# A change to a kernel

A Trainium2 kernel in Tile. Each change is traced through the code before it is run; then its result is given, and at the end why.

## The inputs

From the reference program:

~~~python
D_MODEL = 1024
BATCH = 1
SEQ = 1024
DEPTH = 2
DEC_BATCH = 1
DEC_SEQ = 32
PAST_LEN = 256
CHUNK = 64
Q_BLOCK = 128
PLE_DIM = 256
D_FF = 4 * D_MODEL
MLA_HEADS = 8
MLA_NOPE = 64
MLA_ROPE = 32
MLA_V = 64
MLA_Q_LORA = 384
MLA_KV_LORA = 256
MLA_SCALE = (MLA_NOPE + MLA_ROPE) ** -0.5
RET_HEADS = 8
RET_DK = 32
RET_DV = 64
D_MIX = MLA_HEADS * MLA_V + RET_HEADS * RET_DV
ROPE_THETA = 10000.0
EPS = 1e-6
NEG = -1e30
IN_SPLITS = (MLA_Q_LORA, MLA_KV_LORA, MLA_ROPE, RET_HEADS * RET_DK, RET_HEADS * RET_DK,
             RET_HEADS * RET_DV, RET_HEADS * RET_DV)
D_IN = sum(IN_SPLITS)
kernel_name = "hybrid_mla_retention_streaming_step"
_drawn_inputs = setup_inputs
def setup_inputs(seed: int = 0) -> dict:
    key = jax.random.key(seed)
    ks = jax.random.split(key, 24)
    f32 = jnp.float32
    def nrm(k, shape, scale=1.0):
        return jax.random.normal(k, shape, f32) * scale
    def gain(k, shape):
        return 1.0 + 0.05 * jax.random.normal(k, shape, f32)
    return {
        'x_prompt': nrm(ks[0], (BATCH, SEQ, D_MODEL)),
        'x_sample': nrm(ks[1], (DEC_BATCH, DEC_SEQ, D_MODEL)),
        'cache_ckv': nrm(ks[2], (DEPTH, DEC_BATCH, PAST_LEN, MLA_KV_LORA)),
        'cache_krope': nrm(ks[3], (DEPTH, DEC_BATCH, PAST_LEN, MLA_ROPE)),
        'state_ret': nrm(ks[4], (DEPTH, DEC_BATCH, RET_HEADS, RET_DK, RET_DV)),
        'p_prompt': nrm(ks[5], (DEPTH, BATCH, SEQ, PLE_DIM)),
        'p_sample': nrm(ks[6], (DEPTH, DEC_BATCH, DEC_SEQ, PLE_DIM)),
        'norm_mix_w': gain(ks[7], (DEPTH, D_MODEL)),
        'w_in': nrm(ks[8], (DEPTH, D_MODEL, D_IN), D_MODEL ** -0.5),
        'q_norm_w': gain(ks[9], (DEPTH, MLA_Q_LORA)),
        'w_uq': nrm(ks[10], (DEPTH, MLA_Q_LORA, MLA_HEADS * (MLA_NOPE + MLA_ROPE)), MLA_Q_LORA ** -0.5),
        'kv_norm_w': gain(ks[11], (DEPTH, MLA_KV_LORA)),
        'w_ukv': nrm(ks[12], (DEPTH, MLA_KV_LORA, MLA_HEADS * (MLA_NOPE + MLA_V)), MLA_KV_LORA ** -0.5),
        'ret_gn_w': gain(ks[13], (DEPTH, RET_HEADS * RET_DV)),
        'w_out': nrm(ks[14], (DEPTH, D_MIX, D_MODEL), D_MIX ** -0.5),
        'norm_ffn_w': gain(ks[15], (DEPTH, D_MODEL)),
        'w_ff1': nrm(ks[16], (DEPTH, D_MODEL, D_FF), D_MODEL ** -0.5),
        'w_ff2': nrm(ks[17], (DEPTH, D_FF, D_MODEL), D_FF ** -0.5),
        'norm_ple_w': gain(ks[18], (DEPTH, D_MODEL)),
        'w_ple_gate': nrm(ks[19], (DEPTH, D_MODEL, D_MODEL), D_MODEL ** -0.5),
        'w_ple_proj': nrm(ks[20], (DEPTH, PLE_DIM, D_MODEL), PLE_DIM ** -0.5),
        'final_norm_w': gain(ks[21], (D_MODEL,)),
    }
def setup_inputs(seed=0):
    import zlib
    import numpy as np
    out = dict(_drawn_inputs(seed))
    spreads = {}
    factors = {'q_norm_w': 8.0, 'norm_ple_w': 7.07}
    for name, (base, spread) in spreads.items():
        noise = np.random.default_rng([zlib.crc32(name.encode()), seed]).standard_normal(out[name].shape)
        drawn = base * np.exp(spread * noise) if base else spread * noise
        out[name] = __import__('jax').numpy.asarray(drawn.astype(out[name].dtype))
    for name, factor in factors.items():
        out[name] = (out[name] * factor).astype(out[name].dtype)
    return out
~~~

## The kernel

This version passes the check below. Parts that the changes do not touch are left out, as marked.

~~~python
from contextlib import ExitStack
import numpy as np
import concourse.bass as bass
from concourse import mybir
from concourse._compat import with_exitstack
F32 = mybir.dt.float32
F32R = mybir.dt.float32r
I32 = mybir.dt.int32
AF = mybir.ActivationFunctionType
ALU = mybir.AluOpType
AX = mybir.AxisListType
PSUM = bass.MemoryType.PSUM
DRAM = bass.MemoryType.DRAM
DM, SEQ, DEC, PAST, DEPTH = 1024, 1024, 32, 256, 2
T = SEQ + DEC
# ... lines 16 to 22 stand in the diff
GR = [(0, 384), (384, 384), (768, 288)]
TOK = [0, 128, 256, 384, 512, 640, 768, 896, 928]
SHUF = list(range(16, 32)) + list(range(16))
ROWS = 46
C_ID, C_ONE, C_BM, C_HM, C_KRC, C_KRS, C_KD, C_GL, C_QD, C_NV = (
# ... lines 28 to 30 left out
def stream_plan():
    plan = [("rq", m, 1024) for m in range(2)] + [("rk", m, 1024) for m in range(2)]
    for pc in range(4):
# ... lines 34 to 47 stand in the diff
        plan.append(("pg", m, 1024))
    return plan
class Core:
    def __init__(self, ctx, tc, wflat):
        self.tc, self.nc, self.wflat = tc, tc.nc, wflat
        self.sb = ctx.enter_context(tc.tile_pool(name="sb", bufs=1))
        self.psp = ctx.enter_context(tc.tile_pool(name="psp", bufs=1, space=PSUM))
        self.dram = ctx.enter_context(tc.tile_pool(name="dram", bufs=1, space=DRAM))
        self.blocks, off = [], 0
        for _ in range(DEPTH):
            for kind, _, n in stream_plan():
                self.blocks.append((kind, n, off))
                off += 128 * n
        self.n_dma = self.n_split = self.n_taken = self.n_done = 0
# ... lines 62 to 67 stand in the diff
    def row(self, n, dt=F32, w=T):
        return self.sb.tile([128, w], dt, name=self.name(n), tag="row", bufs=ROWS)
    def rrow(self, n, w=T):
        return self.row(n, F32R, w)
    def pair(self, n):
        return self.rrow(n + "h"), self.rrow(n + "l")
# ... lines 74 to 80 stand in the diff
        return self.psp.tile([128, 2, 512], F32, name=self.name(n), tag="ps2", bufs=2)
    def load(self):
        if self.n_dma == len(self.blocks):
            return
        _, n, off = self.blocks[self.n_dma]
# ... lines 86 to 90 left out
    def cut(self):
# ... lines 92 to 94 left out
        hi, lo = self.rrow("wh", n), self.rrow("wl", n)
# ... lines 96 to 103 left out
    def take(self, kind):
        assert self.blocks[self.n_taken][0] == kind
        if self.n_split == self.n_taken:
            self.cut()
        self.n_taken += 1
        return self.hl.pop(self.n_taken - 1)
    def unit(self, ns):
        self.t += ns
        self.pump()
        while True:
            ready = [d for d in self.due if d[0] <= self.t]
            if not ready:
                return
            self.due = [d for d in self.due if d[0] > self.t]
            for d in ready:
                d[1]()
    def later(self, ns, fn):
        self.due.append((self.t + ns, fn))
    def flush(self):
        while self.due:
# ... lines 124 to 126 left out
        self.due.remove(d)
        d[1]()
# ... lines 129 to 137 stand in the diff
                i += 1
    def mul(self, out, a, b):
# ... lines 140 to 148 stand in the diff
            out=lo, in0=src, scalar=w, in1=hi.bitcast(F32), op0=ALU.mult, op1=ALU.subtract)
    def ssq(self, accs, g, src, first):
        gn = GR[g][1]
        if first:
            accs[g] = self.tmp("acc")
            self.nc.scalar.activation(out=accs[g][:, :gn], in_=src, func=AF.Square)
        else:
            q = self.tmp("sq")
            self.nc.scalar.activation(out=q[:, :gn], in_=src, func=AF.Square)
# ... lines 158 to 164 stand in the diff
                        op0=ALU.mult, op1=ALU.add)
        for _ in range(3):
# ... lines 167 to 173 stand in the diff
        def compact():
            ps = self.bank("cp")
            for j, t in enumerate(TOK[3 * g : 3 * g + 3]):
                nc.tensor.matmul(ps[:, j : j + 1], lhsT=acc[:, t - g0 : t - g0 + 128],
                                 rhs=self.ones[:, 0:1], start=True, stop=True)
            x = self.small("x")[:, :3]
            y = self.small("y")[:, :3] if r9 is None else r9[:, 3 * g : 3 * g + 3]
            nc.vector.tensor_scalar(out=x, in0=ps[:, :3], scalar1=1.0 / nfeat, scalar2=EPS,
                                    op0=ALU.mult, op1=ALU.add)
            self.rsqrt(y, x)
            d = self.tmp("dg")
            for j in range(3):
                nc.vector.tensor_scalar(out=d[:, 128 * j : 128 * j + 128], in0=self.ident,
                                        scalar1=y[:, j : j + 1], scalar2=None, op0=ALU.mult)
            self.later(d2, lambda: spread(d))
        def spread(d):
            ps = self.bank("bc")
            for o, i, n in [(0, 0, 128), (128, 128, 128), (256, 256, 128) if g < 2 else (256, 352, 32)]:
                nc.tensor.matmul(ps[:, o : o + n], lhsT=self.ones, rhs=d[:, i : i + n],
                                 start=True, stop=True)
            sink(g, ps[:, : GR[g][1]])
# ... lines 195 to 204 stand in the diff
class Encoder:
    def __init__(self, c, cs, io):
# ... lines 207 to 209 left out
        self.qd = [[c.dram.tile([128, T], F32, name=f"qd{h}_{s}") for s in range(2)] for h in range(HEADS)]
        self.md = [c.dram.tile([4, 128, T], F32, name=f"md{s}") for s in range(2)]
# ... lines 212 to 218 left out
        for g0, gn in GR:
            for k in range(8):
                nc.sync.dma_start(out=self.H[k][:, g0 : g0 + gn], in_=self.x[k][:, g0 : g0 + gn])
        self.A = [c.pair("a") for _ in range(8)]
# ... lines 223 to 225 left out
        for g, (g0, gn) in enumerate(GR):
# ... lines 227 to 242 left out
    def new_norm(self):
        self.bc = self.c.row("bc")
        self.nst = {}
        self.r9 = self.c.sb.tile([128, 9], F32, name=self.c.name("r9"), tag="r9", bufs=2)
    def keep_norm(self, g, ps):
        g0, gn = GR[g]
# ... lines 249 to 254 left out
    def split_next(self, k, g, gain):
        g0, gn = GR[g]
        hi, lo = self.A[k]
        self.c.wsplit(hi[:, g0 : g0 + gn], lo[:, g0 : g0 + gn], self.H[k][:, g0 : g0 + gn], gain)
    def ends(self, g, accs, gains, sink=None):
# ... lines 260 to 263 left out
    def project(self):
        c, nc, cs = self.c, self.nc, self.cs
        v, sc = nc.vector, nc.scalar
        A = self.A
# ... lines 268 to 271 left out
        for kind in ("rq", "rk"):
            rot[kind] = [c.row(kind) for _ in range(2)]
# ... lines 274 to 280 stand in the diff
                    a, b = c.tmp("ra")[:, :gn], c.tmp("rb")[:, :gn]
                    self.scaled(a, ps, g)
                    v.stream_shuffle(out=b, in_=a, mask=SHUF)
                    c.mul(b, b, rope_s[:, g0 : g0 + gn])
                    c.mul(a, a, rope_c[:, g0 : g0 + gn])
                    c.add(rot[kind][m][:, g0 : g0 + gn], a, b)
# ... lines 287 to 292 left out
        krt = c.sb.tile([128, 9, ROPE], F32, name=c.name("krt"), tag="krt", bufs=1)
        self.kry = c.sb.tile([128, 9, ROPE], F32, name=c.name("kry"), tag="kry", bufs=1)
        self.half9 = c.sb.tile([128, 9], F32, name=c.name("half9"), tag="half9", bufs=1)
        v.tensor_scalar(out=self.half9, in0=self.r9, scalar1=0.5, scalar2=None, op0=ALU.mult)
# ... lines 297 to 303 stand in the diff
                for ev in events.pop(u, []):
                    ev()
                u += 1
        assert not events
        self.A = None
        self.queries()
    def token_major(self, pc, rv, gs, gnw, krt=None):
        c, sc, v = self.c, self.nc.scalar, self.nc.vector
# ... lines 312 to 315 left out
        for t, tok in enumerate(TOK):
# ... lines 317 to 322 left out
            half = slice(512 * (t % 2) + 256 * (pc % 2), 512 * (t % 2) + 256 * (pc % 2) + 256)
# ... lines 324 to 336 left out
    def rope_key(self, krt):
        c, v, cs = self.c, self.nc.vector, self.cs
        cos = cs[:, C_KRC : C_KRC + 144].rearrange("p (t j) -> p t j", j=16)
        sin = cs[:, C_KRS : C_KRS + 144].rearrange("p (t j) -> p t j", j=16)
        x1, x2 = krt[:, :, 0:16], krt[:, :, 16:32]
        y = self.kry
        a, b = (c.tmp("k")[:, :144].rearrange("p (t j) -> p t j", j=16) for _ in range(2))
        c.mul(a, x1, cos)
        c.mul(b, x2, sin)
        v.tensor_tensor(out=y[:, :, 0:16], in0=a, in1=b, op=ALU.subtract)
        a, b = (c.tmp("k")[:, :144].rearrange("p (t j) -> p t j", j=16) for _ in range(2))
        c.mul(a, x1, sin)
        c.mul(b, x2, cos)
        c.add(y[:, :, 16:32], a, b)
        self.nc.sync.dma_start(out=self.kr_o[self.layer], in_=y)
        return
        yield
    def retention(self, rq, rk, rv, gs):
        c, nc, cs = self.c, self.nc, self.cs
        v, sc, te = nc.vector, nc.scalar, nc.tensor
        hm = cs[:, C_HM : C_HM + 4]
        bm = cs[:, C_BM : C_BM + 512]
        live = {}
        o = {}
        def state(smp):
            s = c.sb.tile([128, 2, 256], F32, name=c.name("st"), tag="st", bufs=2)
            if smp:
                raw = c.tmp("st0")[:, :128].rearrange("p (b e) -> p b e", b=2)
                nc.sync.dma_start(out=raw, in_=self.st0[self.layer])
                for hf in range(2):
                    c.mul(s[:, hf].rearrange("p (h e) -> p h e", e=64),
                          raw[:, hf].unsqueeze(1).to_broadcast([128, 4, 64]),
# ... lines 369 to 379 stand in the diff
                state(smp)
# ... lines 381 to 395 stand in the diff
            bd = live.pop("bd")
            ps = c.bank2()
# ... lines 398 to 403 stand in the diff
            dec = cs[:, C_KD + 8 * smp : C_KD + 8 * smp + 8]
# ... lines 405 to 427 stand in the diff
            for hf in range(2):
                gl = C_GL + 2 * smp + hf
                v.scalar_tensor_tensor(out=s[:, hf], in0=s[:, hf], scalar=cs[:, gl : gl + 1],
                                       in1=u[:, 256 * hf : 256 * hf + 256], op0=ALU.mult, op1=ALU.add)
            if t >= 7:
                nc.sync.dma_start(out=self.st_o[self.layer, smp], in_=s)
            if t % 2 == 0:
# ... lines 435 to 452 stand in the diff
            ps = c.bank()
            for k in range(4):
                te.transpose(ps[:, 128 * k : 128 * k + 128], oc[:, 128 * k : 128 * k + 128], c.ident)
            c.t += 440
            n, lo = (128, 0) if t < 8 else (32, 96)
            hl = c.rrow("rm", w=8 * n)
            three = [hl[:, 4 * n * s : 4 * n * s + 4 * n].rearrange("p (k n) -> p k n", n=n) for s in range(2)]
# ... lines 460 to 476 stand in the diff
        raw = [c.row("ckv") for _ in range(2)]
        self.CK = [c.pair("ck") for _ in range(2)]
        accs = {}
        def sink(g, ps):
            g0, gn = GR[g]
            for m in range(2):
                r = raw[m][:, g0 : g0 + gn]
                nc.vector.scalar_tensor_tensor(out=r, in0=r, scalar=self.nv(27 + m), in1=ps,
                                               op0=ALU.mult, op1=ALU.mult)
                c.split(self.CK[m][0][:, g0 : g0 + gn], self.CK[m][1][:, g0 : g0 + gn], r)
                if g == 2:
                    nc.sync.dma_start(out=self.ckv_o[self.layer, m], in_=raw[m])
# ... lines 489 to 495 stand in the diff
                r = raw[m][:, g0 : g0 + gn]
                self.scaled(r, ps, g)
                c.ssq(accs, g, r, m == 0)
                if m == 1:
                    c.norm(accs[g], g, KVL, sink)
                yield
    def latent_q(self):
        c, nc = self.c, self.nc
        self.Q = [c.pair("q") for _ in range(3)]
# ... lines 505 to 509 left out
        def sink(g, ps):
            g0, gn = GR[g]
            for e in range(2):
                c.mul(self.rot[e][:, g0 : g0 + gn], self.rot[e][:, g0 : g0 + gn], ps)
# ... lines 514 to 520 stand in the diff
                q = c.tmp("ql")[:, :gn]
                self.scaled(q, ps, g)
                c.ssq(accs, g, q, m == 0)
                c.wsplit(self.Q[m][0][:, g0 : g0 + gn], self.Q[m][1][:, g0 : g0 + gn], q, self.nv(24 + m))
                if m == 2:
                    self.qst[g] = c.norm(accs[g], g, QL, sink)
# ... lines 527 to 549 stand in the diff
        v, te = nc.vector, nc.tensor
        self.K = [c.pair("k") for _ in range(2)]
        ks = [c.rrow("ks", w=576) for _ in range(2)]
        self.KS = [(r[:, :288], r[:, 288:]) for r in ks]
        self.shared = [slice(64, 128), slice(0, 64)]
        self.own = [slice(0, 64), slice(64, 128)]
# ... lines 556 to 566 left out
        for b in range(3):
            ps = c.bank()
            for t in range(4 if b < 2 else 1):
                src = dup[:, 512 * b + 128 * t : 512 * b + 128 * t + 128] if b < 2 else dup8
# ... lines 571 to 580 left out
        c.split(cp[:, :512], cp[:, 512:], raw)
        self.CP = [(cp[:, 256 * k : 256 * k + 256], cp[:, 512 + 256 * k : 768 + 256 * k]) for k in range(2)]
    def keys(self, p):
        c = self.c
        w = self.ukv
        base = 512 + 256 * (p % 2)
# ... lines 587 to 606 stand in the diff
        w = self.ukv
        self.V = [c.pair("v") for _ in range(2)]
        self.VS = (c.rrow("vsh", w=768), c.rrow("vsl", w=768))
        def tile(ps, key):
            c.mm3(ps, [(*key(k), w[0][:, 256 * k : 256 * k + 256], w[1][:, 256 * k : 256 * k + 256])
                       for k in range(2)])
        for b in range(4):
            ps = c.bank()
            for i in range(2):
# ... lines 616 to 632 stand in the diff
        c.ahead = 2
        self.M = []
        items = []
        for h in range(HEADS):
            order = [0, 3, "s", 1, 2] if h < 7 else [0, 2, "s", 1, 3]
            items += [(h, j) for j in order]
        P, PT = {}, {}
        q = {}
        def load_q(h):
            if h < HEADS:
                q[h] = c.pair("qa")
                for s in range(2):
                    nc.gpsimd.dma_start(out=q[h][s], in_=self.qd[h][s])
        load_q(0)
        self.ukv = c.take("ukv")
        self.keys(0)
        self.values()
        for m, (h, j) in enumerate(items + [(None, None)] * 2):
            if h is not None:
                if m % 5 == 0:
                    q.pop(h - 1, None)
                    load_q(h + 1)
                    if h % 2 == 0:
                        if h:
                            if h == 4:
                                vw = self.ukv
                                self.ukv = c.take("ukv")
                            self.keys(h // 2)
                            if h == 4:
                                c.n_done += 1
                        if h == 6:
                            self.load_ret()
                self.K_cur = self.K[h % 2]
                if j == "s":
                    P[m] = [self.score_sample(h, q[h])]
                else:
                    P[m] = [self.score(h, 2 * j, q[h])]
            if m >= 2:
                self.weigh(items[m - 2], PT.pop(m - 2))
                if m == 21:
                    self.values()
            if h is not None and j != "s":
# ... lines 675 to 680 stand in the diff
        self.CK = self.CP = self.K = self.KS = self.V = self.VS = self.ukv = self.M = self.MR = self.PTS = None
        self.K_cur = None
    def load_ret(self):
        c, nc = self.c, self.nc
        self.MR = [c.pair("mr") for _ in range(4)]
# ... lines 686 to 688 left out
    def softmax(self, ps, rows, shape, n, masked):
# ... lines 690 to 693 left out
        nm, s, r = c.small("nm")[rows, 0:1], c.small("s")[rows, 0:1], c.small("r")[rows, 0:1]
        v.tensor_reduce(out=nm, in_=ps, axis=shape, op=ALU.max, negate=True)
        P = c.row("P", w=n) if n > 384 else c.tmp("P", n)
        o = P[rows, :n]
# ... lines 698 to 705 stand in the diff
        k = self.K[h % 2]
        n = 128 * (i + 1)
        nb = 1 if n <= 512 else 2
        w = n // nb
        ps = c.bank2("S")
        qs = [x[:, 128 * i : 128 * i + 128] for x in q]
# ... lines 712 to 716 left out
    def score_sample(self, h, q):
        c = self.c
        ps = c.bank2("S")
        c.mm3(ps[:, 0, :288], [(q[0][:, 928:1056], q[1][:, 928:1056], *self.KS[h % 2])])
        c.unit(370)
        return self.softmax(ps[96:128, 0, :288], slice(96, 128), AX.X, 288, None)
    def turn_weights(self, item, P):
# ... lines 724 to 729 stand in the diff
            ps = c.bank()
# ... lines 731 to 737 stand in the diff
        for b in range(j + 1):
            last = b == j
            ps = c.bank()
            o = 0
            for kb in (2 * b, 2 * b + 1):
                for qt in range(2):
                    if kb <= 2 * j + qt:
# ... lines 745 to 751 stand in the diff
    def weigh(self, item, PT):
        c = self.c
        h, j = item
        p, e = h // 2, h % 2
        s = self.own[e]
        vc = slice(128 * (p % 2), 128 * (p % 2) + 128)
        if len(self.M) == p:
            self.M.append(c.pair("m"))
        M = self.M[p]
        if j == "s":
            if h % 4 != 3:
                return
            pts = self.PTS.rearrange("p (s b n) -> p s b n", s=2, b=3)
            for p in (h // 2 - 1, h // 2):
                ps = c.bank()[:, :64]
                n = slice(64 * (p % 2), 64 * (p % 2) + 64)
                for b in range(3):
                    r = slice(0, 128) if b < 2 else slice(96, 128)
                    v = [x[r, 256 * b + 128 * (p % 2) : 256 * b + 128 * (p % 2) + 128] for x in self.VS]
# ... lines 771 to 777 stand in the diff
        for kb in range(2 * j + 2):
            v = [x[:, 256 * (kb % 4) : 256 * (kb % 4) + 256][:, vc] for x in self.V[kb // 4]]
            pt = PT[kb // 2]
            n = 256 if kb <= 2 * j else 128
# ... lines 782 to 788 stand in the diff
        self.H = [c.row("h") for _ in range(8)]
        for k in range(8):
            nc.sync.dma_start(out=self.H[k], in_=self.hd[k] if self.layer else self.x[k])
        self.new_norm()
# ... lines 793 to 799 stand in the diff
            h = self.H[m][:, g0 : g0 + gn]
            c.add(h, h, ps)
# ... lines 802 to 805 left out
    def eight(self, kind, one):
# ... lines 807 to 810 left out
        ws = [self.c.take(kind) for _ in range(2)]
        for g in range(3):
            for m in (6, 7):
                one(m, g, ws[m - 6])
    def ffn(self):
# ... lines 816 to 826 stand in the diff
                    r = c.tmp("r")[:, :gn]
                    s = c.tmp("s")[:, :gn]
# ... lines 829 to 866 stand in the diff
        for k in range(2):
            raw = c.row("praw")
            nc.sync.dma_start(out=raw, in_=self.p[self.layer, k])
            self.PP.append(c.pair("p"))
            c.wsplit(*self.PP[k], raw, 0.5)
    def ple(self):
        c, nc = self.c, self.nc
        bc, nst = self.bc, self.nst
        last = self.layer == DEPTH - 1
        accs, wp = {}, {}
# ... lines 877 to 883 stand in the diff
            z, u = c.tmp("z")[:, :gn], c.tmp("u")[:, :gn]
# ... lines 885 to 891 stand in the diff
            nc.vector.scalar_tensor_tensor(out=u, in0=z, scalar=1.0, in1=pj, op0=ALU.add, op1=ALU.mult)
            h = self.H[m][:, g0 : g0 + gn]
            c.add(h, h, u)
# ... lines 895 to 908 left out
        ws = [get(6), get(7)]
# ... lines 910 to 912 left out
        self.PP = None
    def finish(self, g, ps):
        c, nc = self.c, self.nc
        g0, gn = GR[g]
# ... lines 917 to 923 left out
def drive(gen):
    for _ in gen:
# ... lines 926 to 928 left out
def tile_encoder(ctx: ExitStack, tc, *aps):
    nc = tc.nc
    io = dict(zip(_IO, aps))
    c = Core(ctx, tc, io.pop("w"))
    cs = c.sb.tile([128, NC], F32, name="cs")
    with tc.manual_schedule():
        nc.sync.dma_start(out=cs, in_=io.pop("cst"))
        c.ident, c.ones = cs[:, C_ID : C_ID + 128], cs[:, C_ONE : C_ONE + 128]
        Encoder(c, cs, io).run()
def blk(w):
    return w.reshape(-1, 128, w.shape[1]).transpose(1, 0, 2).reshape(128, -1)
def tables():
    f = np.float32
    pos = np.concatenate([np.arange(SEQ), PAST + np.arange(DEC)]).astype(f)
    half = ROPE // 2
# ... lines 944 to 963 left out
    own = (i[:, None] // 32 == np.arange(4)[None, :]).astype(float)
    cst[:, C_BM : C_BM + 512] = np.tile(np.repeat(own, 64, 1), (1, 2))
    cst[:, C_HM : C_HM + 4] = own
    tok = np.array(TOK)[:, None] + i[None, :]
# ... lines 968 to 971 left out
    for hf in range(2):
# ... lines 973 to 978 left out
def stream(i):
    out = []
    swap = np.r_[16:32, 0:16]
    for l in range(DEPTH):
# ... lines 983 to 985 left out
        for kind, x, n in stream_plan():
# ... lines 987 to 989 left out
            elif kind == "tm":
                pc, k0, nk, w = x
                b = blk(tm[128 * k0 : 128 * (k0 + nk), 256 * pc : 256 * pc + w])
            elif kind == "uq":
# ... lines 994 to 999 left out
                b = np.concatenate(b, 1)
            elif kind == "ukv":
                kv = w_ukv.reshape(KVL, HEADS, 128)
                vv = kv[:, 4 * x : 4 * x + 4, 64:].reshape(KVL, 256)
                kk = [kv[:, 4 * x + 2 * j : 4 * x + 2 * j + 2, :64].reshape(KVL, 128) for j in range(2)]
                b = np.concatenate([blk(vv), blk(kk[0]), blk(kk[1])], 1)
# ... lines 1006 to 1016 stand in the diff
def layout(i):
    both = lambda a, b: np.concatenate([a, b], -2)
# ... lines 1019 to 1035 left out
def unlay(r):
    y = r["y"].reshape(DM, T).T
    ckv = r["ckv_o"].reshape(DEPTH, KVL, T).transpose(0, 2, 1)
# ... lines 1039 to 1046 left out
    return tuple(np.ascontiguousarray(o) for o in out)
def kernel(**inputs):
# ... lines 1049 to 1053 left out
    aps = {k: nc.dram_tensor(k, a.shape, mybir.dt.from_np(a.dtype), kind="ExternalInput").ap()
           for k, a in arrays.items()}
    for k, shape in _OUTS.items():
        aps[k] = nc.dram_tensor(k, shape, F32, kind="ExternalOutput").ap()
# ... lines 1058 to 1061 left out
~~~

## The check

Each version is built for the chip and then run in the instruction-level simulator with its race detector on. The run must end, and the outputs must be finite and agree with the reference within bounds. A version can fail by a data race, a semaphore race, a deadlock, NaN or inf, wrong values, a read of memory that it has not written, or a refusal by the build. The simulator fills memory that was never written with NaN and refuses most reads of bytes that still belong to an earlier tile. Tile gives a tile its slot at its first write; tiles of one tag take their slots in the order in which the code first writes them, while other ready work may be reordered; a deadlock over slots is found when the kernel is built.

## Change 1, to the kernel above

~~~diff
--- before.py
+++ after.py
@@ -16,7 +16,8 @@
 HEADS, NOPE, ROPE, VD, QL, KVL = 8, 64, 32, 64, 384, 256
 RDK, RDV = 32, 64
 DFF, PLE = 4096, 256
-NCH = DFF // 256
+FCH = 512
+NCH, FT = DFF // FCH, FCH // 128
 SCALE = (NOPE + ROPE) ** -0.5
 EPS = 1e-6
 NEG = -1e30
@@ -34,14 +35,12 @@
         w = 256 if pc < 3 else 288
         ks = [4, 4] if pc < 3 else [3, 3, 2]
         plan += [("tm", (pc, sum(ks[:i]), n, w), n * w) for i, n in enumerate(ks)]
-    plan += [("ckv", m, 1024) for m in range(2)] + [("ql", m, 1024) for m in range(3)]
+    plan += [("ql", m, 1024) for m in range(3)] + [("ckv", m, 1024) for m in range(2)]
     plan += [("uq", b, 768) for b in range(4)] + [("ukv", b, 1024) for b in range(2)]
     plan += [("out", m, 1024) for m in range(8)]
-    plan += [("ff1", m, 1024) for m in range(2)]
     for c in range(NCH):
-        if c + 1 < NCH:
-            plan += [("ff1", 2 * c + 2 + m, 1024) for m in range(2)]
-        plan += [("ff2", (c, b), 1024) for b in range(2)]
+        plan += [("ff1", FT * c + m, 1024) for m in range(FT)]
+        plan += [("ff2", (c, b), 1024) for b in range(4)]
     for m in range(8):
         if m % 4 == 0:
             plan.append(("pp", m // 4, 1024))
@@ -62,6 +61,7 @@
         self.raw, self.hl = {}, {}
         self.ahead, self.n_raw = 4, 2
         self.t, self.due, self.uid = 0.0, [], 0
+        self.pend = []
     def name(self, n):
         self.uid += 1
         return f"{n}_{self.uid}"
@@ -74,7 +74,7 @@
     def tmp(self, n, w=384):
         return self.sb.tile([128, w], F32, name=self.name(n), tag="tmp", bufs=8)
     def small(self, n, w=8):
-        return self.sb.tile([128, w], F32, name=self.name(n), tag="small", bufs=32)
+        return self.sb.tile([128, w], F32, name=self.name(n), tag=f"small{w}", bufs=32 if w == 8 else 2)
     def bank(self, n="ps"):
         return self.psp.tile([128, 512], F32, name=self.name(n), tag="ps", bufs=4)
     def bank2(self, n="ps2"):
@@ -129,9 +129,20 @@
     def need(self, state):
         while not state["done"]:
             self.next_due()
+    def hold(self, out, fn):
+        self.pend.append((out.tensor.name, fn))
+    def tick(self, keep=0):
+        while len(self.pend) > keep:
+            self.pend.pop(0)[1]()
+    def settle(self, *aps):
+        names = {a.tensor.name for a in aps}
+        if any(p[0] in names for p in self.pend):
+            self.tick()
     def mm3(self, ps, terms, start=True, stop=True):
         n = 3 * len(terms)
         i = 0
+        if self.pend:
+            self.settle(*(a for term in terms for a in term))
         for lh, ll, rh, rl in terms:
             for a, b in ((lh, rh), (lh, rl), (ll, rh)):
                 self.nc.tensor.matmul(ps, lhsT=a, rhs=b, start=start and i == 0, stop=stop and i == n - 1)
@@ -140,9 +151,14 @@
         self.nc.vector.tensor_tensor(out=out, in0=a, in1=b, op=ALU.mult)
     def add(self, out, a, b):
         self.nc.vector.tensor_tensor(out=out, in0=a, in1=b, op=ALU.add)
-    def split(self, hi, lo, src):
+    def split(self, hi, lo, src, late=False):
         self.nc.scalar.copy(hi, src)
-        self.nc.vector.tensor_tensor(out=lo, in0=src, in1=hi.bitcast(F32), op=ALU.subtract)
+        def low():
+            self.nc.vector.tensor_tensor(out=lo, in0=src, in1=hi.bitcast(F32), op=ALU.subtract)
+        if late:
+            self.hold(lo, low)
+        else:
+            low()
     def wsplit(self, hi, lo, src, w):
         self.nc.scalar.activation(out=hi, in_=src, func=AF.Copy, scale=w)
         self.nc.vector.scalar_tensor_tensor(
@@ -158,7 +174,7 @@
             self.add(accs[g][:, :gn], accs[g][:, :gn], q[:, :gn])
     def rsqrt(self, y, x):
         v = self.nc.vector
-        t = self.small("nt")[:, : x.shape[1]]
+        t = self.small("nt", max(8, x.shape[1]))[:, : x.shape[1]]
         v.tensor_scalar(out=t.bitcast(I32), in0=x.bitcast(I32), scalar1=1, scalar2=None,
                         op0=ALU.logical_shift_right)
         v.tensor_scalar(out=y.bitcast(I32), in0=t.bitcast(I32), scalar1=-1, scalar2=0x5F3759DF,
@@ -167,7 +183,7 @@
             self.mul(t, y, y)
             v.scalar_tensor_tensor(out=t, in0=t, scalar=-0.5, in1=x, op0=ALU.mult, op1=ALU.mult)
             v.scalar_tensor_tensor(out=y, in0=t, scalar=1.5, in1=y, op0=ALU.add, op1=ALU.mult)
-    def norm(self, acc, g, nfeat, sink, r9=None, d1=1200, d2=2600):
+    def norm(self, acc, g, nfeat, sink, r9=None, d1=3600, d2=3600):
         nc = self.nc
         g0 = GR[g][0]
         state = {"done": False}
@@ -195,10 +211,10 @@
             state["done"] = True
         self.later(d1, compact)
         return state
-    def product(self, w, nk, a, g, evac, stride=128, off=0):
+    def product(self, w, nk, a, g, off=0):
         g0, gn = GR[g]
         ps = self.bank()[:, :gn]
-        cut = [slice(off + stride * k, off + stride * k + 128) for k in range(nk)]
+        cut = [slice(off + 128 * k, off + 128 * k + 128) for k in range(nk)]
         self.mm3(ps, [(w[0][:, cut[k]], w[1][:, cut[k]], a[k][0][:, g0 : g0 + gn], a[k][1][:, g0 : g0 + gn])
                       for k in range(nk)])
         return ps
@@ -274,7 +290,7 @@
             for m in range(2):
                 w = c.take(kind)
                 for g, (g0, gn) in enumerate(GR):
-                    ps = c.product(w, 8, A, g, None)
+                    ps = c.product(w, 8, A, g)
                     if g == 2:
                         c.n_done += 1
                     c.unit(24 * (gn / 2.4 + 3))
@@ -297,7 +313,7 @@
         events = self.retention(rot["rq"], rot["rk"], rv, gs)
         del rot, rv
         dense = [lambda: self.token_major(2, None, gs, gnw, krt), lambda: self.token_major(3, None, gs, gnw, krt),
-                 lambda: self.rope_key(krt), self.latent_kv, self.latent_q]
+                 lambda: self.rope_key(krt), self.latent_q, self.latent_kv]
         u = 0
         for gen in dense:
             for _ in gen():
@@ -369,11 +385,11 @@
                           hm.unsqueeze(2).to_broadcast([128, 4, 64]))
             else:
                 v.memset(s, 0.0)
-            live["s"] = s
+            live["s", smp] = s
         def table(smp):
             d = c.row("dec", w=1024)
             nc.sync.dma_start(out=d, in_=self.dtab[smp])
-            live["d"] = d
+            live["d", smp] = d
         def prep(t):
             smp = int(t == 8)
             if t in (0, 8):
@@ -381,15 +397,13 @@
                 table(smp)
             tok = TOK[t]
             bd = c.row("bd", w=1024)
-            for hf in range(2):
-                q = rq[hf][:, tok : tok + 128]
-                c.mul(bd[:, 512 * hf : 512 * hf + 512].rearrange("p (h n) -> p h n", n=128),
-                      q.unsqueeze(1).to_broadcast([128, 4, 128]),
-                      hm.unsqueeze(2).to_broadcast([128, 4, 128]))
             qd = c.tmp("qd")
             for hf in range(2):
                 off = C_QD + 256 * smp + 128 * hf
                 c.mul(qd[:, 128 * hf : 128 * hf + 128], rq[hf][:, tok : tok + 128], cs[:, off : off + 128])
+            for h in range(8):
+                sc.activation(out=bd[:, 128 * h : 128 * h + 128], in_=rq[h // 4][:, tok : tok + 128],
+                              func=AF.Copy, scale=hm[:, h % 4 : h % 4 + 1])
             live["bd"], live["qd", t] = bd, qd
         def scores(t):
             tok, smp = TOK[t], int(t == 8)
@@ -398,6 +412,7 @@
             kt = c.bank()
             for hf in range(2):
                 te.transpose(kt[:, 128 * hf : 128 * hf + 128], rk[hf][:, tok : tok + 128], c.ident)
+            for hf in range(2):
                 te.matmul(ps[:, hf], lhsT=rk[hf][:, tok : tok + 128], rhs=bd[:, 512 * hf : 512 * hf + 512],
                           start=True, stop=True)
             kd = c.tmp("kd")[:, :256]
@@ -405,23 +420,24 @@
             c.mul(kd.rearrange("p (h d) -> p h d", d=32), kt[:, :256].rearrange("p (h d) -> p h d", d=32),
                   dec.unsqueeze(2).to_broadcast([128, 8, 32]))
             am = c.row("am", w=1024)
-            c.mul(am.rearrange("p (b n) -> p b n", b=2), ps, live["d"].rearrange("p (b n) -> p b n", b=2))
+            for hf in range(2):
+                c.mul(am[:, 512 * hf : 512 * hf + 512], ps[:, hf], live["d", smp][:, 512 * hf : 512 * hf + 512])
             live["kd", t], live["am", t] = kd, am
             c.t += 2000
         def mix(t):
             smp = int(t == 8)
-            am, kd, qd, s = live.pop(("am", t)), live.pop(("kd", t)), live.pop(("qd", t)), live["s"]
+            am, kd, qd, s = live.pop(("am", t)), live.pop(("kd", t)), live.pop(("qd", t)), live["s", smp]
             vt = rv[t // 2][:, 512 * (t % 2) : 512 * (t % 2) + 512]
             po, ss = c.bank(), c.bank()
+            for hf in range(2):
+                te.matmul(ss[:, 256 * hf : 256 * hf + 256], lhsT=kd[:, 128 * hf : 128 * hf + 128],
+                          rhs=vt[:, 256 * hf : 256 * hf + 256], start=True, stop=True)
             for hf in range(2):
                 te.matmul(po[:, 256 * hf : 256 * hf + 256], lhsT=qd[:, 128 * hf : 128 * hf + 128], rhs=s[:, hf],
                           start=True, stop=False)
                 for h in range(4 * hf, 4 * hf + 4):
                     te.matmul(po[:, 64 * h : 64 * h + 64], lhsT=am[:, 128 * h : 128 * h + 128],
                               rhs=vt[:, 64 * h : 64 * h + 64], start=False, stop=h == 4 * hf + 3)
-            for hf in range(2):
-                te.matmul(ss[:, 256 * hf : 256 * hf + 256], lhsT=kd[:, 128 * hf : 128 * hf + 128],
-                          rhs=vt[:, 256 * hf : 256 * hf + 256], start=True, stop=True)
             c.t += 3600
             u = c.row("su", w=512)
             c.mul(u, ss, bm)
@@ -435,18 +451,23 @@
                 o[t // 2] = c.row("o", w=1024)
             oc = o[t // 2][:, 512 * (t % 2) : 512 * (t % 2) + 512]
             o3, p3 = oc.rearrange("p (h e) -> p h e", e=64), po.rearrange("p (h e) -> p h e", e=64)
-            mu, x, r = c.small("mu"), c.small("x"), c.small("r")
+            mu = c.small("mu")
             v.tensor_reduce(out=mu, in_=p3, axis=AX.X, op=ALU.add)
             v.tensor_scalar(out=mu, in0=mu, scalar1=-1.0 / 64, scalar2=None, op0=ALU.mult)
             c.add(o3, p3, mu.unsqueeze(2).to_broadcast([128, 8, 64]))
+        def spread(t):
+            oc = o[t // 2][:, 512 * (t % 2) : 512 * (t % 2) + 512]
             sq = c.row("osq", w=512)
             sc.activation(out=sq, in_=oc, func=AF.Square)
-            v.tensor_reduce(out=x, in_=sq.rearrange("p (h e) -> p h e", e=64), axis=AX.X, op=ALU.add)
+            v.tensor_reduce(out=self.var[:, t], in_=sq.rearrange("p (h e) -> p h e", e=64), axis=AX.X, op=ALU.add)
+        def roots(t0, n):
+            x = self.var[:, t0 : t0 + n].rearrange("p t h -> p (t h)")
             v.tensor_scalar(out=x, in0=x, scalar1=1.0 / 64, scalar2=EPS, op0=ALU.mult, op1=ALU.add)
-            c.rsqrt(r, x)
-            c.mul(o3, o3, r.unsqueeze(2).to_broadcast([128, 8, 64]))
+            c.rsqrt(self.rs[:, t0 : t0 + n].rearrange("p t h -> p (t h)"), x)
         def gate(t):
             half = slice(512 * (t % 2), 512 * (t % 2) + 512)
+            o3 = o[t // 2][:, half].rearrange("p (h e) -> p h e", e=64)
+            c.mul(o3, o3, self.rs[:, t].unsqueeze(2).to_broadcast([128, 8, 64]))
             c.mul(o[t // 2][:, half], o[t // 2][:, half], gs[t // 2][:, half])
         def turn(t):
             oc = o[t // 2][:, 512 * (t % 2) : 512 * (t % 2) + 512]
@@ -460,17 +481,28 @@
             c.split(three[0], three[1], ps.rearrange("p (k n) -> p k n", n=128)[:, :, lo:])
             tok = TOK[t] + lo
             for s in range(2):
-                nc.sync.dma_start(out=self.md[s].rearrange("k p t -> p k t")[:, :, tok : tok + n], in_=three[s].bitcast(F32))
+                nc.sync.dma_start(out=self.md[s].rearrange("k p t -> p k t")[:, :, tok : tok + n],
+                                  in_=three[s].bitcast(F32))
+        self.var = c.sb.tile([128, 9, 8], F32, name=c.name("var"), tag="var", bufs=1)
+        self.rs = c.sb.tile([128, 9, 8], F32, name=c.name("rs"), tag="rs", bufs=1)
         events = {}
+        def at(u, fn, *args):
+            events.setdefault(u, []).append(lambda: fn(*args))
         prep(0)
         for t in range(9):
-            at = [(2 * t, scores), (2 * t + 1, mix)]
+            at(2 * t, scores, t)
+            if t:
+                at(2 * t, spread, t - 1)
             if t < 8:
-                at.append((2 * t + 1, lambda i: prep(i + 1)))
-            g = max(10 + t, 2 * t + 2)
-            at += [(g, gate), (g + 1, turn)]
-            for u, fn in at:
-                events.setdefault(u, []).append(lambda fn=fn, t=t: fn(t))
+                at(2 * t + 1, prep, t + 1)
+            at(2 * t + 1, mix, t)
+        at(10, roots, 0, 4)
+        at(18, spread, 8)
+        at(18, roots, 4, 5)
+        for t in range(9):
+            u = 11 + 2 * t if t < 4 else 14 + t
+            at(u, gate, t)
+            at(u + 1, turn, t)
         return events
     def latent_kv(self):
         c, nc = self.c, self.nc
@@ -489,7 +521,7 @@
         for m in range(2):
             w = c.take("ckv")
             for g, (g0, gn) in enumerate(GR):
-                ps = c.product(w, 8, self.A, g, None)
+                ps = c.product(w, 8, self.A, g)
                 if g == 2:
                     c.n_done += 1
                 c.unit(24 * (gn / 2.4 + 3))
@@ -514,7 +546,7 @@
         for m in range(3):
             w = c.take("ql")
             for g, (g0, gn) in enumerate(GR):
-                ps = c.product(w, 8, self.A, g, None)
+                ps = c.product(w, 8, self.A, g)
                 if g == 2:
                     c.n_done += 1
                 c.unit(24 * (gn / 2.4 + 3))
@@ -527,23 +559,31 @@
                 yield
     def queries(self):
         c, nc = self.c, self.nc
+        qs = {}
+        def store(h):
+            for s, q in enumerate(qs.pop(h)):
+                nc.sync.dma_start(out=self.qd[h][s], in_=q.bitcast(F32))
         for h in range(HEADS):
             if h % 2 == 0:
                 w = c.take("uq")
             q = c.pair("qh")
             for g, (g0, gn) in enumerate(GR):
-                ps = c.product(w, 3, self.Q, g, None, off=384 * (h % 2))
+                ps = c.product(w, 3, self.Q, g, off=384 * (h % 2))
                 if h % 2 == 1 and g == 2:
                     c.n_done += 1
                 c.unit(9 * (gn / 2.4 + 3))
                 z = c.tmp("qz")[:, :gn]
                 c.need(self.qst[g])
                 c.mul(z, ps, self.rot[h % 2][:, g0 : g0 + gn])
-                c.split(q[0][:, g0 : g0 + gn], q[1][:, g0 : g0 + gn], z)
-            for s in range(2):
-                nc.sync.dma_start(out=self.qd[h][s], in_=q[s].bitcast(F32))
+                c.tick()
+                if g == 0 and h:
+                    store(h - 1)
+                c.split(q[0][:, g0 : g0 + gn], q[1][:, g0 : g0 + gn], z, late=True)
+            qs[h] = q
             if h == 1:
                 self.keys_begin()
+        c.tick()
+        store(HEADS - 1)
         self.Q = self.rot = None
     def keys_begin(self):
         c, nc = self.c, self.nc
@@ -587,20 +627,21 @@
         for g in range(4):
             gn = GR[g][1] if g < 3 else PAST
             if g < 3:
-                ps = c.product(w, 2, self.CK, g, None, off=base)
+                ps = c.product(w, 2, self.CK, g, off=base)
             else:
                 ps = c.bank()[:, :PAST]
                 c.mm3(ps, [(w[0][:, base + 128 * k : base + 128 * k + 128],
                             w[1][:, base + 128 * k : base + 128 * k + 128], *self.CP[k]) for k in range(2)])
+            c.tick()
             for e in range(2):
                 s = self.own[e]
                 if g < 2:
-                    c.split(*(k[s, GR[g][0] : GR[g][0] + gn] for k in self.K[e]), ps[s])
+                    c.split(*(k[s, GR[g][0] : GR[g][0] + gn] for k in self.K[e]), ps[s], late=True)
                 elif g == 2:
-                    c.split(*(k[s, 768:1024] for k in self.K[e]), ps[s, 0:256])
-                    c.split(*(k[s, 256:288] for k in self.KS[e]), ps[s, 256:288])
+                    c.split(*(k[s, 768:1024] for k in self.K[e]), ps[s, 0:256], late=True)
+                    c.split(*(k[s, 256:288] for k in self.KS[e]), ps[s, 256:288], late=True)
                 else:
-                    c.split(*(k[s, 0:256] for k in self.KS[e]), ps[s])
+                    c.split(*(k[s, 0:256] for k in self.KS[e]), ps[s], late=True)
             c.unit(6 * (gn / 2.4 + 3))
     def values(self):
         c = self.c
@@ -616,17 +657,18 @@
                 t = 256 * b + 128 * i
                 tile(ps[:, 256 * i : 256 * i + 256],
                      lambda k: (self.CK[k][0][:, t : t + 128], self.CK[k][1][:, t : t + 128]))
+            c.tick()
             o = 512 * (b % 2)
-            c.split(*(x[:, o : o + 512] for x in self.V[b // 2]), ps)
+            c.split(*(x[:, o : o + 512] for x in self.V[b // 2]), ps, late=True)
             c.unit(1300)
         ps = c.bank()
         for i in range(2):
             tile(ps[:, 256 * i : 256 * i + 256],
                  lambda k: tuple(x[:, 128 * i : 128 * i + 128] for x in self.CP[k]))
-        c.split(*(x[:, 0:512] for x in self.VS), ps)
+        c.split(*(x[:, 0:512] for x in self.VS), ps, late=True)
         ps = c.bank()
         tile(ps[:, :256], lambda k: tuple(x[:, 928:1056] for x in self.CK[k]))
-        c.split(*(x[:, 512:768] for x in self.VS), ps[:, :256])
+        c.split(*(x[:, 512:768] for x in self.VS), ps[:, :256], late=True)
         c.unit(2000)
     def attend(self):
         c, nc = self.c, self.nc
@@ -675,6 +717,7 @@
                 P[m].append(self.score(h, 2 * j + 1, q[h]))
             if 1 <= m <= len(items):
                 PT[m - 1] = self.turn_weights(items[m - 1], P.pop(m - 1))
+        c.tick()
         c.n_done += 1
         c.ahead = 4
         self.A = self.M + self.MR
@@ -698,8 +741,11 @@
         if len(ps.shape) == 3:
             o = o.rearrange("p (b n) -> p b n", b=ps.shape[1])
         nc.scalar.activation(out=o, in_=ps, func=AF.Exp, bias=nm, accum_out=s)
-        v.reciprocal(out=r, in_=s)
-        v.tensor_scalar(out=P[rows, :n], in0=P[rows, :n], scalar1=r, scalar2=None, op0=ALU.mult)
+        c.tick()
+        def normal():
+            v.reciprocal(out=r, in_=s)
+            v.tensor_scalar(out=P[rows, :n], in0=P[rows, :n], scalar1=r, scalar2=None, op0=ALU.mult)
+        c.hold(P, normal)
         return P
     def score(self, h, i, q):
         c = self.c
@@ -724,6 +770,7 @@
         c, nc = self.c, self.nc
         te = nc.tensor
         h, j = item
+        c.settle(*P)
         if j == "s":
             if h % 4 == 0:
                 self.PTS = c.rrow("pts", w=768)
@@ -731,7 +778,7 @@
             for b, o in enumerate((0, 128, 160)):
                 te.transpose(ps[:, 32 * b : 32 * b + 32], P[0][96:128, o : o + 128], c.ident[96:128, 96:128])
             to = self.PTS.rearrange("p (s b h n) -> p s b h n", s=2, b=3, h=4)
-            c.split(to[:, 0, :, h % 4], to[:, 1, :, h % 4], ps[:, :96].rearrange("p (b n) -> p b n", b=3))
+            c.split(to[:, 0, :, h % 4], to[:, 1, :, h % 4], ps[:, :96].rearrange("p (b n) -> p b n", b=3), late=True)
             c.unit(330)
             return None
         out = []
@@ -745,7 +792,7 @@
                         te.transpose(ps[:, o : o + 128], P[qt][:, 128 * kb : 128 * kb + 128], c.ident)
                         o += 128
             pt = c.rrow("pt", w=1024)
-            c.split(pt[:, :o], pt[:, 512 : 512 + o], ps[:, :o])
+            c.split(pt[:, :o], pt[:, 512 : 512 + o], ps[:, :o], late=True)
             out.append(pt)
             c.unit(o * 0.85)
         return out
@@ -771,7 +818,7 @@
                     c.mm3(ps, [(*v, pts[r, 0, b, n], pts[r, 1, b, n])], b == 0, b == 2)
                 for e in range(2):
                     c.split(*(x[self.own[e], 1024:1056] for x in self.M[p]),
-                            ps[self.own[e], 32 * e : 32 * e + 32])
+                            ps[self.own[e], 32 * e : 32 * e + 32], late=True)
                 c.unit(960)
             return
         ps = c.bank()[:, :256]
@@ -782,7 +829,7 @@
             o = 256 * (kb % 2)
             c.mm3(ps[:, 256 - n :], [(*v, pt[:, o : o + n], pt[:, 512 + o : 512 + o + n])],
                   kb == 0, kb == 2 * j + 1)
-        c.split(*(x[s, 256 * j : 256 * j + 256] for x in M), ps[s])
+        c.split(*(x[s, 256 * j : 256 * j + 256] for x in M), ps[s], late=True)
         c.unit((2 * j + 2) * 327)
     def out_proj(self):
         c, nc = self.c, self.nc
@@ -793,7 +840,7 @@
         accs = {}
         def one(m, g, w):
             g0, gn = GR[g]
-            ps = c.product(w, 8, self.A, g, None)
+            ps = c.product(w, 8, self.A, g)
             if g == 2:
                 c.n_done += 1
             c.unit(24 * (gn / 2.4 + 3))
@@ -816,11 +863,11 @@
         c, nc = self.c, self.nc
         accs, hid = {}, {}
         def first(i):
-            hid[i] = [c.pair("f") for _ in range(2)]
-            for m in range(2):
+            hid[0] = [c.pair("f") for _ in range(FT)]
+            for m in range(FT):
                 w = c.take("ff1")
                 for g, (g0, gn) in enumerate(GR):
-                    ps = c.product(w, 8, self.A, g, None)
+                    ps = c.product(w, 8, self.A, g)
                     if g == 2:
                         c.n_done += 1
                     c.unit(24 * (gn / 2.4 + 3))
@@ -829,38 +876,35 @@
                     nc.vector.scalar_tensor_tensor(out=r, in0=ps, scalar=0.0, in1=self.rms(g),
                                                    op0=ALU.max, op1=ALU.mult)
                     nc.scalar.activation(out=s, in_=r, func=AF.Square)
-                    c.split(hid[i][m][0][:, g0 : g0 + gn], hid[i][m][1][:, g0 : g0 + gn], s)
+                    c.split(hid[0][m][0][:, g0 : g0 + gn], hid[0][m][1][:, g0 : g0 + gn], s)
         def second(i, m, g, w):
             g0, gn = GR[g]
-            ps = c.product(w, 2, hid[i], g, None, off=256 * (m % 4))
-            c.unit(6 * (gn / 2.4 + 3))
+            ps = c.product(w, FT, hid[0], g, off=512 * (m % 2))
+            c.unit(3 * FT * (gn / 2.4 + 3))
             h = self.H[m][:, g0 : g0 + gn]
             c.add(h, h, ps)
             if i == NCH - 1:
                 self.split_next(m, g, self.nv(16 + m))
                 c.ssq(accs, g, h, m == 0)
-        first(0)
         for i in range(NCH):
-            if i + 1 < NCH:
-                first(i + 1)
-            if i == NCH - 1:
-                self.load_ple()
-            if i < NCH - 1:
-                for b in range(2):
-                    w = c.take("ff2")
-                    for m in range(4 * b, 4 * b + 4):
-                        for g in range(3):
-                            second(i, m, g, w)
-                    c.n_done += 1
-            else:
+            first(i)
+            last = i == NCH - 1
+            for b in range(2 if last else 4):
+                w = c.take("ff2")
+                for m in (2 * b, 2 * b + 1):
+                    for g in range(3):
+                        second(i, m, g, w)
+                c.n_done += 1
+            if last:
                 ws = [c.take("ff2") for _ in range(2)]
                 self.new_norm()
                 for g in range(3):
-                    for m in range(8):
-                        second(i, m, g, ws[m // 4])
+                    for m in range(4, 8):
+                        second(i, m, g, ws[m // 2 - 2])
                     self.nst[g] = c.norm(accs[g], g, DM, self.keep_norm, self.r9)
                 c.n_done += 2
-            hid.pop(i)
+        hid.pop(0)
+        self.load_ple()
     def load_ple(self):
         c, nc = self.c, self.nc
         self.PP = []
@@ -877,7 +921,7 @@
         nrm = {}
         def one(m, g, w):
             g0, gn = GR[g]
-            ps = c.product(w, 8, self.A, g, None)
+            ps = c.product(w, 8, self.A, g)
             if g == 2:
                 c.n_done += 1
             c.unit(24 * (gn / 2.4 + 3))
@@ -885,7 +929,7 @@
             c.need(nst[g])
             c.mul(z, ps, bc[:, g0 : g0 + gn])
             nc.scalar.activation(out=z, in_=z, func=AF.Tanh, scale=0.5)
-            pj = c.product(wp[m // 4], 2, self.PP, g, None, off=256 * (m % 4))
+            pj = c.product(wp[m // 4], 2, self.PP, g, off=256 * (m % 4))
             if g == 2 and m % 4 == 3:
                 c.n_done += 1
             c.unit(6 * (gn / 2.4 + 3))
@@ -1006,11 +1050,12 @@
             elif kind in ("out", "ff1", "pg"):
                 src = {"out": "w_out", "ff1": "w_ff1", "pg": "w_ple_gate"}[kind]
                 b = blk(i[src][l][:, 128 * x : 128 * x + 128])
+            elif kind == "ff2":
+                src = i["w_ff2"][l][FCH * x[0] : FCH * x[0] + FCH]
+                b = np.concatenate([blk(src[:, 128 * m : 128 * m + 128]) for m in (2 * x[1], 2 * x[1] + 1)], 1)
             else:
-                rows, first = ((slice(256 * x[0], 256 * x[0] + 256), 4 * x[1]) if kind == "ff2"
-                               else (slice(0, 256), 4 * x))
-                src = i["w_ff2" if kind == "ff2" else "w_ple_proj"][l][rows]
-                b = np.concatenate([blk(src[:, 128 * m : 128 * m + 128]) for m in range(first, first + 4)], 1)
+                src = i["w_ple_proj"][l]
+                b = np.concatenate([blk(src[:, 128 * m : 128 * m + 128]) for m in range(4 * x, 4 * x + 4)], 1)
             assert b.shape == (128, n), (kind, x, b.shape, n)
             out.append(b.ravel())
     return np.concatenate(out)
~~~

### Trace

1. Hunks in order.
- Constants and plan: FCH=512, NCH=8, FT=4. `ql` goes before `ckv`, and `ff1`/`ff2` are regrouped.
- `Core`: `pend`, `hold`, `tick`, `settle`; `split(late=True)` defers the `lo` subtraction; `small` gets width tags; `norm` delays become 3600; `product` loses `evac` and `stride`.
- Retention: `live` keyed by `smp`, `bd` built on ScalarE, `var`/`rs` tiles, new event times.
- `queries`, `keys`, `values`, `softmax`, `turn_weights`, `weigh`: late lows, tag `ps` (4 one-bank slots), tag `row`.
- `ffn`: four pairs in `hid[0]`, four `ff2` blocks, `load_ple` last. Host `ff2` packing follows.

2. Does the `ff2` packing agree with its reader? A block concatenates two `blk` of [512,128], each [128,512], so n=1024. `product(w, FT, ..., off=512 * (m % 2))` reads 512 columns at 0 or 512. The last chunk takes blocks 0,1, then `ws[m // 2 - 2]` maps m=4,5 to 0 and m=6,7 to 1. `take` meets 4 `ff1`, then 4 `ff2`, as planned. Agrees.

3. FFN rows: can the new `hid` lack slots? `first(i)` follows every `second(i-1)` in the code, so old pairs have had all their readers. H 8, A 16, bc 1 and hid 8 make 33, leaving 13 for weights. At the last chunk `split_next` rewrites A only after `first(7)` has read it. Closes as far as the printed lines show.

4. Retention. `prep(8)` is queued at u=15 before `mix(7)`, hence the keys `live["s", 0]` and `live["s", 1]`; `st` has 2 slots. `spread(3)` is at u=8 and `roots(0,4)` at 10, with the first `gate` at 11. `spread(8)` is at 18, then `roots(4,5)`, then `gate(4)`, in insertion order. Every `var` column is written before it is read. `rsqrt` widths 32 and 40 get their own tags. `hm[:, h % 4 : h % 4 + 1]` is a [128,1] scale, legal on ScalarE. In `mix`, `ss` and `po` are separate banks, and in `po` the second `start=True` comes after the first half's group has ended; the Trainium skill's PSUM page says it clears bits, not data. Closes.

5. Is CK ready for `keys` and `values` with `ckv` last? Query units are 1467, 1467, 1107 ns per head, so t after the last `ckv` norm is 4041 at h=0,g=2: `compact` fires there and `spread` is due at 7641. At h=1,g=2, t=8082, so `spread` fires inside `unit` before `keys_begin`. Closes.

6. Late lows: can a reader see an unwritten `lo`? `mm3` settles by tensor name. `turn_weights` settles P before its transposes. `store` follows a `tick`. `attend` ends in `tick`. The names of `pt` and PTS cover both halves. No early read found.

7. A held low also keeps its source bank alive, since it reads `ps`. Can more than 4 `ps` banks be wanted before a `tick`? `keys`: each group ticks after its product, so the peak is 2 banks plus whatever it enters with. `values`: V b=3 and the two VS splits leave 3 banks pending; the next `softmax` ticks before another `bank()`, because `score` uses `bank2`. At m=10 `keys` is entered with two pending `pt` banks (item 8, j=1), so its first product is the third. These fit.

8. `turn_weights`: the loop `for b in range(j + 1)` does `ps = c.bank()` and `c.split(pt[:, :o], pt[:, 512 : 512 + o], ps[:, :o], late=True)` with no `tick`. j=3 takes four banks. What is already pending on entry? Order for h=0 is `[0, 3, "s", 1, 2]`.
- m=0: score twice, no weigh.
- m=1 (j=3): two scores; `turn_weights(items[0])`, j=0, leaves one pending `pt` low.
- m=2 (j="s"): `score_sample` calls `softmax`, whose `c.tick()` empties everything, including the last P of item 1; then `c.hold(P, normal)` for the sample's P.
- Then `weigh(items[0])`: one bank, `c.split(*(x[s, 256 * j : 256 * j + 256] for x in M), ps[s], late=True)`. Its `mm3` operands (V, pt) are not pending. Pending: [normal s, low M]; one bank held.
- `if h is not None and j != "s"` is false, so no second `score`, no `tick`.
- `turn_weights(items[1])`, j=3.

9. Does `c.settle(*P)` rescue it? P holds the two tiles of item 1. Both normalisations were already emitted (second score at m=1, `score_sample` at m=2). Their names are not in `pend`, so no tick. `unit` runs `pump` and due functions; `pend` is new and unprinted lines are unchanged, so they cannot tick. Nothing flushes.

10. Bank count at m=2: M source 1, b=0 makes 2, b=1 makes 3, b=2 makes 4, and b=3 asks for a fifth with `bufs=4`. Every one of the four still has a reader (its low) that the code issues later. The next `tick` is in `softmax` at m=3, after `v.tensor_reduce(out=nm, in_=ps, ...)`.

11. Does the machine escape? The b=3 transposes on TensorE wait for a `ps` slot. The releasing lows sit on VectorE behind that `tensor_reduce`, which needs the m=3 score matmuls, which sit on TensorE behind the transposes. The Trainium skill's PSUM page calls VectorE strict FIFO and has matmuls start and complete in program order. That is a cycle in code order, and the kernel is under `tc.manual_schedule()`. M's low is also the first write of M's `lo` row tile, after `pt` b=3 in tag order, so it cannot be moved ahead. A reordered `pt` low could free a bank, but a manual schedule gives little reason to expect that. The same pattern recurs for h=1 to 6.

12. Remaining places: `queries` holds at most one pending bank per tick, and `weigh` for "s" holds two. The added tiles take about a kilobyte; the SBUF total cannot be formed from the printed lines. The step that fails first is the fifth `ps` bank at m=2 in layer 0, independent of data. The forecast is a slot deadlock, found when the kernel is built.

Verdict before the run: it deadlocks (chance of passing: 9 in 100).

### Result

The version deadlocked.

~~~text
DeadlockException: Deadlock detected!
Tile ps_632_3866 (needed by I-3867, InstMatmult from kernel.py::792) is waiting for a slot of tag 'ps' of pool 'psp' (bufs=4); all of that tag's slots are held by ps_625_3837, ps_626_3845, ps_628_3852, ps_630_3859.
If the tiles on a line above must be live at the same time, raise bufs= for their tag or give some of them another tag.
  line 1103, in kernel: with _tile.TileContext(nc) as tc:
~~~

## Trying a fix

Step 10 found it. `ps_632` is the fifth bank, b=3. Of the holders, `ps_625` is the source of M, and `ps_626`, `ps_628` and `ps_630` belong to b=0 to 2. The loop needs its own `tick`, placed after the transposes as in `keys`.

~~~diff
--- before.py
+++ after.py
@@ -792,4 +792,5 @@
                         te.transpose(ps[:, o : o + 128], P[qt][:, 128 * kb : 128 * kb + 128], c.ident)
                         o += 128
+            c.tick()
             pt = c.rrow("pt", w=1024)
             c.split(pt[:, :o], pt[:, 512 : 512 + o], ps[:, :o], late=True)
~~~

Each pass now emits the older lows before adding its own, so the loop peaks at two banks: the pending one and the current one. The end of `values` still reaches three, which fits. Every deferred low keeps its order after its `scalar.copy`. What remains is whatever the deadlock hid: `row` slots in later heads or in `ffn`, the `tmp` slot held across `keys_begin`, and races. These rest on lines left out, but passing is likelier than not. Chance of passing: 75 in 100.

The patched version passed the check.

The run confirms the added `c.tick()`, and none of the forecast's hidden faults showed; the patched version was not run on a chip. The patch cures the fault and keeps the deferral: each low of the loop is still issued after the next pass's transposes, or at a later flush for the last one. A `normal` or an M low still pending on entry is now issued in the first pass instead of at a later flush, mostly the next `softmax`. "The loop needs its own `tick`" is too strong: by count, one flush ahead of the loop would leave exactly four banks, though that was not run.

## Why change 1 failed

A slot frees only when every use of its tile is done. Here the last uses of the four banks are held lows, which the code issues only in the next `softmax`, behind a reduction that waits for matmuls behind the fifth bank's transposes. The message names the waiting tile and the four holders; that the freeing lows come later is read from the code. Before the change, `split` emitted the low at once, so in this loop each bank's last reader stood in the code before the next bank was asked for.

On a chip. The build stops while the instructions are being ordered, so no program exists and nothing reaches a chip.

The trace in hindsight. The forecast was right, and step 10 decided it. Step 7's "the peak is 2 banks plus whatever it enters with" is false: the first tick of `keys` clears the inherited banks, so with two on entry the peak is three, as its own m=10 line counts. Step 11 rests partly on a guess about what `tc.manual_schedule()` lets the scheduler move; the result settles that doubt, since no reordering freed a bank. Steps 3 and 5 lean on left-out lines of `load`, `pump` and the key set-up. Step 12's bound of one pending bank in `queries` holds but is loose: the low held there reads `z`, a `tmp` tile, and holds no bank. The build of the failing version stopped first, so the places that steps 2 to 6 closed were not run in it; the patched version keeps those lines and passed with them.

To carry over. When a change defers an instruction that uses a pooled tile, in PSUM or SBUF, count the tiles of that tag whose last use is still held back when another is first written. Do so on every path, including iterations that skip the flushing call, and compare the count with the tag's `bufs`. One tile too many deadlocks when the uses that would free a slot can come only behind the instruction that waits for it.
